# A change to a kernel

A Trainium2 kernel in raw Bass. Each change is traced through the code before it is run; then its result is given, and at the end why.

## The inputs

From the reference program:

~~~python
D_MODEL = 1024
BATCH = 1
SEQ = 256
DEPTH = 2
GRID_W = 64
CTX_LEN = 256
QBLK = 128
ROPE_THETA = 10000.0
EPS = 1e-6
NEG = -1e30
DH = 64
N_BRANCH = 4
BR_WIDTH = 8 * DH
H_A = 8
Q_LORA = 256
KV_LORA = 128
NOPE_A = 64
ROPE_A = 32
V_A = 64
H_B = 8
KV_B = 2
WINDOW = 128
H_C = 8
KH_MAX = 8
KW = 16
H_D = 8
KV_D = 2
D_FF = 256 * (-(-8 * D_MODEL // (3 * 256)))
MOD_CHUNKS = 6
IN_SPLITS = (
    ('a_cq', Q_LORA), ('a_ckv', KV_LORA), ('a_kr', ROPE_A),
    ('b_q', H_B * DH), ('b_k', KV_B * DH), ('b_v', KV_B * DH),
    ('c_q', H_C * DH), ('c_k', H_C * DH), ('c_v', H_C * DH),
    ('d_q', H_D * DH), ('d_k', KV_D * DH), ('d_v', KV_D * DH),
    ('gate', N_BRANCH * D_MODEL),
)
IN_COLS = sum(w for _, w in IN_SPLITS)
kernel_name = 'hybrid_gated_mixer_dit'
_drawn_inputs = setup_inputs
def setup_inputs(seed: int = 0) -> dict:
    key = jax.random.key(seed)
    ks = jax.random.split(key, 23)
    f32 = jnp.float32
    def nrm(k, shape, std):
        return jax.random.normal(k, shape, f32) * std
    def gain(k, n):
        return 1.0 + 0.05 * jax.random.normal(k, (DEPTH, n), f32)
    L = DEPTH
    return {
        'x': nrm(ks[0], (BATCH, SEQ, D_MODEL), 1.0),
        'c': nrm(ks[1], (BATCH, D_MODEL), 1.0),
        'ctx': nrm(ks[2], (BATCH, CTX_LEN, D_MODEL), 1.0),
        'c_ctx': nrm(ks[3], (D_MODEL,), 1.0),
        'w_mod': nrm(ks[4], (L, D_MODEL, MOD_CHUNKS * D_MODEL), 0.5 * D_MODEL ** -0.5),
        'b_mod': nrm(ks[5], (L, MOD_CHUNKS * D_MODEL), 0.02),
        'g_pre_mix': gain(ks[6], D_MODEL),
        'g_post_mix': gain(ks[7], D_MODEL),
        'g_pre_ffn': gain(ks[8], D_MODEL),
        'g_post_ffn': gain(ks[9], D_MODEL),
        'w_in': nrm(ks[10], (L, D_MODEL, IN_COLS), D_MODEL ** -0.5),
        'g_a_q': gain(ks[11], Q_LORA),
        'g_a_kv': gain(ks[12], KV_LORA),
        'w_a_uq': nrm(ks[13], (L, Q_LORA, H_A * (NOPE_A + ROPE_A)), Q_LORA ** -0.5),
        'w_a_ukv': nrm(ks[14], (L, KV_LORA, H_A * (NOPE_A + V_A)), KV_LORA ** -0.5),
        'sink_b': nrm(ks[15], (L, H_B), 0.5),
        'rpb_c': nrm(ks[16], (L, H_C, 2 * KH_MAX - 1, 2 * KW - 1), 0.2),
        'g_d_q': gain(ks[17], DH),
        'g_d_k': gain(ks[18], DH),
        'w_branch': nrm(ks[19], (L, N_BRANCH, BR_WIDTH, D_MODEL), BR_WIDTH ** -0.5),
        'w_out': nrm(ks[20], (L, D_MODEL, D_MODEL), D_MODEL ** -0.5),
        'w_ffn_in': nrm(ks[21], (L, D_MODEL, 2 * D_FF), D_MODEL ** -0.5),
        'w_ffn_out': nrm(ks[22], (L, D_FF, D_MODEL), D_FF ** -0.5),
    }
def setup_inputs(seed=0):
    import zlib
    import numpy as np
    out = dict(_drawn_inputs(seed))
    spreads = {}
    factors = {'g_pre_mix': 3.043,
     'g_post_ffn': 2.845,
     'g_a_q': 8.0,
     'g_a_kv': 4.893,
     'sink_b': 64.0,
     'rpb_c': 6.678,
     'g_d_q': 8.0,
     'g_d_k': 8.0}
    for name, (base, spread) in spreads.items():
        noise = np.random.default_rng([zlib.crc32(name.encode()), seed]).standard_normal(out[name].shape)
        drawn = base * np.exp(spread * noise) if base else spread * noise
        out[name] = jnp.asarray(drawn.astype(out[name].dtype))
    for name, factor in factors.items():
        out[name] = (out[name] * factor).astype(out[name].dtype)
    return out
~~~

## The kernel

This version passes the check below. Parts that the changes do not touch are left out, as marked.

~~~python
from contextlib import ExitStack
import math
import numpy as np
import concourse.bass as bass
from concourse import mybir
ALU = mybir.AluOpType
ACT = mybir.ActivationFunctionType
F32 = mybir.dt.float32
F32R = mybir.dt.float32r
AX_X = mybir.AxisListType.X
P = 128
DEPTH, D, SEQ, CTX, DFF, DH = 2, 1024, 256, 256, 2816, 64
NTOK = SEQ + CTX
KT = D // P
# ... lines 15 to 19 left out
DA = NOPE + ROPE
WIDTHS = (('a_cq', QL), ('a_ckv', KVL), ('a_kr', ROPE), ('b_q', 512), ('b_k', 128), ('b_v', 128),
          ('c_q', 512), ('c_k', 512), ('c_v', 512), ('d_q', 512), ('d_k', 128), ('d_v', 128), ('gate', 4 * D))
OFF = {}
for _n, _w in WIDTHS:
    OFF[_n] = sum(w for _, w in WIDTHS[:len(OFF)])
FT = DFF // P
PIECE = 512
W_RING = 5
L_RING = 4
EX_AFTER = 1000
PV_AFTER = 5000
# ... lines 32 to 37 stand in the diff
MOD0 = 16 * P
MOD0_POOL, MOD0_DVE = 2 * P, 11 * P
ROWS = 85
CONST = {}
# ... lines 42 to 45 left out
NFIRST, NKEPT, NCONST = CONST['power'][1], CONST['halves'][1], CONST['maskB'][1]
# ... lines 47 to 54 left out
QUARTER = 4 * NTOK
RAW_AT, P_AT, PN_AT, BT_AT = 0, 1536, 2560, 3584
FARENA = 4096
RINGS = {'acc': 3, 'raw': 3, 'rawk': 1, 'tmp': 2, 'fil': 2, 'gate': 8, 'Q': 2, 'K': 2, 'V': 2, 'S': 2, 'P': 2, 'Pn': 2, 'T': 1,
# ... lines 59 to 65 stand in the diff
    'yadd': ('y_added',), 'zadd': ('z_added',), 'hadd': ('h_added',), 'sums': ('first_sums',), 'sums_rest': ('sums_done',),
    'wide': ('stat_wide',), 'moment': ('moment_part', 'moment_part', 'moment_part', 'moment_part', 'moment_ready'),
    'pow': ('stat_rstd',), 'gmm': ('piece_used',), 'mstat': ('stat_mean', 'stat_rstd'),
    'stat': ('stat_sum', 'stat_mean', 'stat_rstd', 'stat_wide'),
# ... lines 70 to 72 left out
    'rope': ('rope_sin', 'rope_cos', 'roped'), 'qks': ('op_hi', 'op_lo'), 'vtr': ('v_turned',), 'vs': ('v_hi', 'v_lo'),
# ... lines 74 to 76 left out
    'tr': ('p_turned',), 'trs': ('pt_hi', 'pt_lo'), 'pv': ('pv_done',), 'ov': ('o_hi', 'o_lo'),
# ... lines 78 to 81 left out
class ModPlan:
    def __init__(self, p):
        self.p, self.owed, self.todo, self.per = p, 0.0, [], MOD_COLS // P
        self.fresh, self.free_after, self.layer, self.late = 0, None, 0, []
# ... lines 86 to 89 left out
        self.layer, self.owed = layer, 0.0
# ... lines 91 to 94 left out
        self.p.mods_done.append([key for kind, key, _ in self.p.steps if kind == 'modw'][-1])
    def weigh(self, key, j, sides):
        p, ring = self.p, 'mod1' if key[0] else 'mod'
# ... lines 98 to 109 left out
    def some(self, rate):
        first = True
        self.owed += rate
        while self.todo and self.todo[0][1][0] == self.layer and self.owed >= 1:
# ... lines 114 to 118 left out
            first = False
# ... lines 120 to 125 left out
        self.late = [(key, left - 1) for key, left in self.late]
# ... lines 127 to 140 left out
class Plan:
    def __init__(self):
        self.steps, self.tile = [], {}
        self.slot, self.freed, self.users = {}, {}, {r: [] for r in RINGS}
        self.kgen, self.last_main, self.before = {}, None, {}
        self.mod_after, self.mods_done = {}, []
        self.loads, self.lo, self.on_pool, self.made = [], {}, set(), set()
    def step(self, kind, key, **facts):
        self.steps.append((kind, key, facts))
        self.made.update((name, key) for name in SIGNALS[kind])
    def ready(self, ring):
        users, n = self.users[ring], RINGS[ring]
        return len(users) < n or self.made.issuperset(users[-n])
    def take(self, ring, key, *frees):
# ... lines 155 to 157 left out
        self.freed[ring, key] = users[-n] if len(users) >= n else ()
        users.append(frees)
    def gemm(self, key, pieces, src, kt_of, rows, n, frees, need=(), ring='acc'):
        self.take(ring, key, *frees)
        self.tile[key] = dict(pieces=pieces, src=src, kt=kt_of, rows=rows, n=n, need=need, ring=ring)
        out = []
# ... lines 164 to 169 stand in the diff
def build_plan():
    p = Plan()
    S = p.steps
    def norm_stat(nm, srcs, nh, dim, n, frees):
# ... lines 174 to 186 left out
        for k, ring, frees, c0, cols, n in members:
            p.take(ring, k, *frees)
            p.tile[k] = dict(group=key, ring=ring, rows=cols, n=n)
    def apply(nm, l, which, n, first, posts=None):
        posts = posts or {}
        for kt in range(KT + 1):
# ... lines 193 to 221 left out
    for kt in range(KT):
# ... lines 223 to 238 left out
    for l in range(DEPTH):
        last = l == DEPTH - 1
        nq = SEQ if last else NTOK
        ckv, kr, cq = (l, 'ckv'), (l, 'kr'), [(l, 'cq', 0), (l, 'cq', 1)]
        nm, first = (l, 'pre_mix'), ('first', l, 'mix')
# ... lines 244 to 256 left out
        def proj(name, key, n, c0=0, cols=P, halves=None, frees=(), need=None):
# ... lines 258 to 262 left out
        for b, j, heads in units:
            u = (l, b, j)
            kgen[u] = (l, b, 0) if b in 'BD' else u
            mine, first_head[u] = [], heads[0]
            for side, qt in [('x', 0), ('x', 1)] + ([] if last else [('c', 0)]):
                mine += [(u, h, side, qt) for h in heads]
            items += mine
            of_unit.append(mine)
# ... lines 271 to 274 left out
        def piece_cost(n, kts=4):
            return 3 * kts * n
        TURN = 4 * 256
# ... lines 278 to 286 stand in the diff
                p.take('raw', key, ('op_hi', key), ('op_lo', key))
                p.step('evac', key, rows=(0, rows), n=n)
                if kind == 'D':
# ... lines 290 to 314 left out
        def v_chain(key, gen, free, wide, make=None):
# ... lines 316 to 328 left out
        def projection(u):
            _, b, j = u
# ... lines 331 to 334 left out
            if b == 'A':
                key, qkey = (l, 'A', 'kv', j), (l, 'A', 'q', j)
                def kv():
                    S.extend(p.gemm(key, [dict(w='ukv', l=l, h=j)], 'ckv', lambda _: range(1), P, NTOK,
                                    [('op_lo', key), ('raw_ready', key)], {0: [('op_lo', ckv)]}))
                def kstore():
                    p.take('K', gen, kfree)
                    p.step('qks', key, src='acc', rows=(0, NOPE), n=NTOK, dst=('K', gen))
                qs = chain(qkey, 'A', nq, lambda: p.gemm(
# ... lines 344 to 350 stand in the diff
            done = 'op_lo' if b == 'C' else 'rawsq_ready' if b == 'D' else 'raw_ready'
            qkey, nkey, vkey = ((l, b, x, j) for x in 'qkv')
            qs = chain(qkey, b, nq, lambda: proj(low + '_q', qkey, nq, c0=j * P, halves=halves,
                                                 frees=[(done, qkey)]), 'Q', u, qfree, g=(l, 83))
            if gen != u and j:
                return qs
            ks = chain(nkey, b, NTOK, lambda: proj(low + '_k', nkey, NTOK, c0=own, frees=[(done, nkey)]),
                       'K', gen, kfree, g=(l, 84))
            vs = v_chain(vkey, gen, vfree, P, lambda: proj(low + '_v', vkey, NTOK, c0=own,
                                                           frees=[('raw_ready', vkey)]))
# ... lines 361 to 372 stand in the diff
            p.take('tab', (u, i), ('bias_full', (u, i)))
            p.step('tab', (u, i))
            p.step('bias', (u, i), l=l)
        def emit(item_no):
            k = item_no
            if 1 <= k <= len(items):
                if items[k - 1][0][1] == 'B':
# ... lines 380 to 404 left out
        def emit_pv(k):
            if 2 <= k < len(items) + 2 and (items[k - 2][2] == 'c' or items[k - 2][3] == 1):
                g = items[k - 2][:3]
                p.take('pv', g, ('o_lo', g))
                p.step('pv', g)
                p.step('ov', g)
        per = len(items) // 4
        def gate(dt, n):
# ... lines 413 to 440 stand in the diff
            def flush(self):
                while self.late:
                    self.late.pop(0)()
            def ready(self, owed):
                if not self.todo or owed < self.todo[0][0] / 2:
                    return False
                ring = self.todo[0][2]
                if ring and not p.ready(ring):
                    self.flush()
                return not ring or p.ready(ring)
            def piece(self):
                cost, make, _ = self.todo.pop(0)
                make()
                self.flush()
                while self.todo and not self.todo[0][0]:
                    self.late.append(self.todo.pop(0)[1])
                return cost
            def rest(self):
                while self.todo:
                    self.ready(math.inf)
                    self.piece()
                self.flush()
        fill = Filler()
        def base_cost(k):
            c = 0
            if k < len(items):
                both = items[k][0][1] != 'A'
                if not both or items[k][1] == first_head[items[k][0]]:
                    c += 3 * NTOK if items[k][2] == 'x' else 6 * CTX
            if 2 <= k < len(items) + 2:
                c += TURN
# ... lines 472 to 480 stand in the diff
                gone += c
            return out
        def levels(forced, work):
            lo, hi = 0, sum(forced) + work
            for _ in range(60):
                mid = (lo + hi) / 2
                lo, hi = (mid, hi) if sum(max(0, mid - f) for f in forced) < work else (lo, mid)
            return [max(0, lo - f) for f in forced]
        def run_slot(k, micro, owed):
            emit(k)
            spent, ex, pv, turn = 0, k >= len(items), False, 0
            if l == 0:
                mods.some(MOD_RATE[min(k // per, 3)])
            micro = list(micro)
            while micro or fill.ready(owed):
                more = fill.ready(owed)
                if micro and (not micro[0][0] or not more or turn == 0):
                    cost, make = micro.pop(0)
                    make()
                    if cost:
                        fill.flush()
                        turn = 1
                else:
                    cost, turn = fill.piece(), 0
                    owed -= cost
                spent += cost
# ... lines 507 to 521 left out
        fill.todo = [step for dt in range(AT_START[l]) for step in gate(dt, 0)]
# ... lines 523 to 529 left out
            p.step('stat', nm, srcs=srcs, nh=1, dim=dim, n=n)
        def latent_rstd(nm, n):
            p.take('acc', ('bc', nm), ('normed', nm))
            p.step('bcast', nm, n=n)
# ... lines 534 to 570 stand in the diff
        micros, kept, bias_at = [[] for _ in range(n_slots)], {}, {}
        at_item = 0
        for un, mine in enumerate(of_unit):
# ... lines 574 to 582 stand in the diff
            at_item += len(mine)
        forced = [base_cost(k) + sum(c for c, _ in micros[k]) for k in range(n_slots)]
        for n in range(4):
            a, b = n * per + 3 if n else 0, (n + 1) * per + 3
            if n == 0:
                fill.todo += [step for dt in range(AT_START[l], KT) for step in gate(dt, 0)]
            else:
                fill.todo += up(0, n - 1) + up(1, n - 1)
                for dt in range(KT):
                    fill.todo += gate(dt, n) + (up(dt + 2, n - 1) if dt + 2 < KT else [])
            quota, owed = levels(forced[a:b], sum(c for c, _, _ in fill.todo)), 0
            for k in range(a, b):
                if k in bias_at:
                    bias_steps(*bias_at[k])
                owed = run_slot(k, micros[k], owed + quota[k - a])
# ... lines 598 to 606 left out
        def output(nmo, l, which, pieces_of, src, kts, need, ends=False):
# ... lines 608 to 631 left out
        nm2, first = (l, 'pre_ffn'), ('first', l, 'ffn')
        ks = [(l, f) for f in range(2)]
# ... lines 634 to 673 left out
    p.step('mstat', nmf, nh=1, dim=D, n=SEQ, after=('first_sums', nmf))
    p.step('wide', nmf, n=SEQ, of=1)
    p.take('bc', ('bc', nmf), ('post_scaled', (nmf, KT - 1)))
    p.step('bcast', nmf, n=SEQ)
    for kt in range(KT):
        post(nmf, kt, SEQ)
    for tt in range(SEQ // P):
# ... lines 681 to 687 stand in the diff
                or what == 'first' and key[1] % 2:
            p.on_pool.add(key)
# ... lines 690 to 703 stand in the diff
    loads = [(at['split', use[i - L_RING]] if i >= L_RING else -1, 0, 'piece', key) for i, key in enumerate(use)]
    for ring, keys in zip(('mod', 'mod1'), mod_keys):
        for i, key in enumerate(keys):
            free = at[p.mod_after[key][0], p.mod_after[key][2]] if key in p.mod_after else 0
            if i >= RINGS[ring]:
                free = max(free, at['modw', keys[i - RINGS[ring]]])
            loads.append((free, 1, 'mod', key))
    loads += [(-0.5, 2, 'spill', kt) for kt in range(KT)]
    loads += [(at['gmul', (0, kt, 3)], 2, 'back', kt) for kt in range(KT)]
    p.loads = [(what, key) for _, _, what, key in sorted(loads, key=lambda v: v[:2])]
# ... lines 714 to 716 left out
def build(nc, x, c, ctx, c_ctx, w_mod, b_mod, g_pre_mix, g_post_mix, g_pre_ffn, g_post_ffn, w_in, g_a_q, g_a_kv,
          w_a_uq, w_a_ukv, sink_b, bias_rows, g_d_q, g_d_k, w_branch, w_out, w_ffn_in, w_ffn_out, consts, out):
    plan = build_plan()
    steps, tile = plan.steps, plan.tile
    weights = dict(w_in=w_in, w_mod=w_mod, w_branch=w_branch, w_out=w_out, w_ffn_in=w_ffn_in, w_ffn_out=w_ffn_out)
    count, total = {}, {}
    for kind, key, f in steps:
# ... lines 724 to 727 left out
    for what, key in plan.loads:
# ... lines 729 to 739 left out
    with ExitStack() as es:
        def sb(name, shape, dt=F32):
            return es.enter_context(nc.sbuf_tensor(name, shape, dt))
        sem = {name: es.enter_context(nc.semaphore(name)) for name in total}
        load_sem = [es.enter_context(nc.semaphore(f"load{k}")) for k in range(L_RING)]
# ... lines 745 to 758 left out
        U = [sb(f"U{a}", [P, KT, NTOK], F32R) for a in ('hi', 'lo')]
# ... lines 760 to 779 left out
        C = sb("C", [P, NKEPT])
# ... lines 781 to 786 left out
        par = sb("par", [P, DEPTH, ROWS])
# ... lines 788 to 823 left out
        def gate_tile(key):
            l, dt, _ = key
# ... lines 826 to 845 left out
        def operand(src, part, kt, n):
            if src == 'U':
                return U[part][:, kt, 0:n]
            at = {'cq': (CQ_HI, CQ_LO), 'ckv': (CKV_HI, CKV_LO), 'O': (O_HI, O_LO), 'M': (M_HI, M_LO),
                  'hid': (H_HI, H_LO)}[src][part] + (kt % 8 if src == 'O' else kt) * NTOK
            return z(at, n)
        def w_slice(key, part, kt):
# ... lines 853 to 856 left out
            cols = {'uq': DA, 'ukv': P}.get(pc['w'], pc.get('cols'))
# ... lines 858 to 860 left out
        def last_piece(key):
            of = tile[key].get('group', key)
# ... lines 863 to 880 left out
        def split_places(eng, key, f):
# ... lines 882 to 884 left out
            if f['src'] == 'acc':
                eng.wait_ge(sem['piece_used'], count['piece_used', last_piece(key)])
                src = acc(key)[r0:r1, 0:n]
            else:
                ready = 'roped' if ('roped', key) in count else 'normed'
                eng.wait_ge(sem[ready], count[ready, key])
                src = raw(key)[r0:r1, 0:n]
# ... lines 892 to 903 left out
        def pt_places(it, part):
            if it[2] == 'x':
                q0 = it[3] * P
# ... lines 907 to 919 left out
        def _(sp):
# ... lines 921 to 946 left out
            for what, key in plan.loads:
# ... lines 948 to 951 left out
                if what == 'back':
                    sp.wait_ge(sem['gate_mul'], count['gate_mul', (0, key, 3)])
                    sp.dma_start(H[:, key, :], h_kept[:, key, :]).then_inc(s_back, 16)
                    continue
                if what == 'mod':
# ... lines 957 to 959 left out
                    if key in plan.mod_after:
                        _, name, k_ = plan.mod_after[key]
# ... lines 962 to 970 left out
                done = load_sem[plan.slot['load', key]]
                l = pc['l']
                if pc['w'] == 'uq':
                    h = pc['h']
                    sp.dma_start(dst.rearrange("p (k m) -> p k m", k=2),
                                 w_a_uq[l, :, h * DA:(h + 1) * DA].rearrange("(k p) m -> p k m", p=P)).then_inc(done, 16)
                elif pc['w'] == 'ukv':
                    h = pc['h']
                    sp.dma_start(dst, w_a_ukv[l, :, h * P:(h + 1) * P]).then_inc(done, 16)
                else:
# ... lines 981 to 983 left out
                    for i, c0 in enumerate(pc['starts']):
                        sp.dma_start(dst.rearrange("p (k m) -> p k m", k=pc['nk'])[:, :, i * m:(i + 1) * m],
                                     w[r0:r0 + pc['nk'] * P, c0:c0 + m].rearrange("(k p) m -> p k m", p=P))\
                            .then_inc(done, 16)
            for tt in range(SEQ // P):
                sp.wait_ge(sem['out_copied'], count['out_copied', (tt, 1)])
                sp.dma_start(out[0, tt * P:(tt + 1) * P, :], Y[:, tt * D:(tt + 1) * D]).then_inc(s_out, 16)
# ... lines 991 to 993 left out
        def _(pool):
            for kind, key, f in steps:
# ... lines 996 to 1025 left out
                elif kind in ('yadd', 'zadd', 'hadd'):
                    nm, dt = key
                    n = f['n']
                    what, done = {'yadd': ('ysq', 'y_added'), 'zadd': ('zsq', 'z_added'), 'hadd': ('hz', 'h_added')}[kind]
                    pool.wait_ge(sem[what + '_done'], count[what + '_done', key])
                    pool.wait_ge(sem[what + '_done'], count[what + '_done', (nm, 0)])
                    if dt > 1:
                        pool.wait_ge(sem[done], count[done, (nm, dt - 1)])
                    a = sum_place(what, (nm, 0))[:, 0:n]
                    pool.tensor_tensor(a, a, sum_place(what, key)[:, 0:n], ALU.add).then_inc(sem[done], 1)
# ... lines 1036 to 1056 left out
                elif kind == 'split' and key in plan.on_pool:
# ... lines 1058 to 1060 left out
                    pool.wait_ge(sem['w_hi'], count['w_hi', key])
# ... lines 1062 to 1065 left out
                elif kind == 'gacc':
                    l, dt, n = key
                    pool.wait_ge(sem['gate_mul'], count['gate_mul', key])
                    if n == 1:
                        pool.wait_ge(sem['gate_mul'], count['gate_mul', (l, dt, 0)])
# ... lines 1071 to 1073 left out
                    pool.tensor_tensor(a, a, fil[:, plan.slot['fil', ('gate', key)], 0:f['n']],
                                       ALU.add).then_inc(sem['gate_acc'], 1)
# ... lines 1076 to 1083 left out
        def _(act):
            for kind, key, f in steps:
# ... lines 1086 to 1095 left out
                elif kind == 'split':
# ... lines 1097 to 1100 left out
                    act.activation(w_ring[:, plan.slot['w', key], 0, 0:sz], load_ring[:, plan.slot['load', key], 0:sz],
                                   ACT.Copy).then_inc(sem['w_hi'], 1)
# ... lines 1103 to 1115 left out
                        act.wait_ge(sem['piece_used'], count['piece_used', last_piece(('y', key))])
# ... lines 1117 to 1124 left out
                    act.wait_ge(sem['piece_used'], count['piece_used', last_piece(('y', key))])
# ... lines 1126 to 1131 left out
                elif kind == 'apA':
# ... lines 1133 to 1146 left out
                    act.activation(U[0][:, kt, 0:f['n']], u[:, 0:f['n']], ACT.Copy).then_inc(sem['ap_hi'], 1)
                elif kind in ('evac', 'evacsq'):
                    r0, r1 = f['rows']
                    n = f['n']
                    act.wait_ge(sem['piece_used'], count['piece_used', last_piece(key)])
                    src = acc(key)[r0:r1, 0:n]
                    if kind == 'evac':
                        for name, k_ in plan.freed.get(('raw', key), ()):
                            act.wait_ge(sem[name], count[name, k_])
                        act.activation(raw(key)[r0:r1, 0:n], src, ACT.Copy).then_inc(sem['raw_ready'], 1)
# ... lines 1157 to 1165 left out
                elif kind == 'vs':
# ... lines 1167 to 1169 left out
                    dst, src = v_places(key, f, 0)
                    act.activation(dst, src, ACT.Copy).then_inc(sem['v_hi'], 1)
                elif kind == 'tab':
# ... lines 1173 to 1176 left out
                    act.wait_ge(sem['par_done'], count['par_done', DEPTH - 1])
# ... lines 1178 to 1197 left out
                elif kind == 'trs':
# ... lines 1199 to 1201 left out
                    dst, src = pt_places(key, 0)
                    act.activation(dst, src, ACT.Copy).then_inc(sem['pt_hi'], 1)
                elif kind == 'ov':
                    act.wait_ge(sem['pv_done'], count['pv_done', key])
                    if key[0][1:] in (('C', 0), ('D', 0)):
                        done = ('up', (key[0][0], KT - 1, 'CD'.index(key[0][1])))
                        act.wait_ge(sem['piece_used'], count['piece_used', (done, 0)])
                    dst, src, _ = o_places(key)
                    act.activation(dst, src, ACT.Copy).then_inc(sem['o_hi'], 1)
                elif kind == 'gsig':
                    n = f['n']
                    act.wait_ge(sem['piece_used'], count['piece_used', last_piece(('gate', key))])
# ... lines 1214 to 1217 left out
                    act.activation(gate_tile(key)[:, 0:n], acc(('gate', key))[:, 0:n],
                                   ACT.Tanh, scale=0.5).then_inc(sem['gate_tanh'], 1)
# ... lines 1220 to 1225 left out
                elif kind == 'fsig':
                    n = f['n']
                    act.wait_ge(sem['piece_used'], count['piece_used', last_piece(('fa', key))])
# ... lines 1229 to 1237 left out
                elif kind == 'tout':
                    tt, half = key
# ... lines 1240 to 1244 left out
        def _(dve):
            for kind, key, f in steps:
# ... lines 1247 to 1271 left out
                elif kind == 'par':
                    dve.wait_ge(sem['par_turned'], count['par_turned', key])
                    dve.tensor_copy(par[:, key, :], acc(('par', key))[:, 0:ROWS]).then_inc(sem['par_done'], 1)
                elif kind == 'split' and key not in plan.on_pool:
# ... lines 1276 to 1278 left out
                    dve.wait_ge(sem['w_hi'], count['w_hi', key])
# ... lines 1280 to 1302 left out
                elif kind == 'modadd':
                    l, _ = key
# ... lines 1305 to 1311 left out
                    dve.wait_ge(sem['par_done'], count['par_done', l])
                    dve.tensor_tensor(mod[:, l, c0:c1, 0:ns],
                                      sums[:, 0:2 * (c1 - c0)].rearrange("p (c s) -> p c s", s=2)[:, :, 0:ns],
                                      par[:, l, c0:c1].unsqueeze(2).to_broadcast([P, c1 - c0, ns]),
                                      ALU.add).then_inc(sem['mod_ready'], 1)
# ... lines 1317 to 1331 left out
                elif kind in ('stat', 'mstat'):
# ... lines 1333 to 1337 left out
                        dve.wait_ge(sem[f['after'][0]], count[f['after']])
# ... lines 1339 to 1343 left out
                    dve.tensor_scalar(stat[:, 0, 0:m], sums[:, 0:m], 1.0 / f['dim'], EPS, ALU.mult,
                                      ALU.add).then_inc(sem['stat_mean'], 1)
# ... lines 1346 to 1352 left out
                elif kind == 'wide':
# ... lines 1354 to 1357 left out
                    dve.tensor_copy(wide[:, 0:f['n']].rearrange("p (m w) -> p m w", w=P),
                                    stat[:, f['of'], 0:m].unsqueeze(2).to_broadcast([P, m, P])).then_inc(sem['stat_wide'], 1)
                elif kind == 'moment':
# ... lines 1361 to 1363 left out
                    done = count['moment_part', key] - 4
                    r, a, h2 = stat[:, 1, 0:m], stat[:, 2, 0:m], stat[:, 5, 0:m]
                    dve.tensor_tensor(a, bank[5][:, 4:4 + m], r, ALU.mult).then_inc(sem['moment_part'], 1)
                    dve.wait_ge(sem['moment_part'], done + 1)
                    dve.scalar_tensor_tensor(out=a, in0=bank[5][:, 0:m], scalar=2.0, in1=a, op0=ALU.mult,
                                             op1=ALU.add).then_inc(sem['moment_part'], 1)
                    dve.wait_ge(sem['moment_part'], done + 2)
                    dve.tensor_tensor(a, a, r, ALU.mult).then_inc(sem['moment_part'], 1)
                    dve.wait_ge(sem['moment_part'], done + 3)
                    dve.tensor_tensor(h2, h2, a, ALU.add).then_inc(sem['moment_part'], 1)
                    dve.wait_ge(sem['moment_part'], done + 4)
                    dve.tensor_scalar(stat[:, 3, 0:m], h2, 1.0 / D, EPS, ALU.mult,
                                      ALU.add).then_inc(sem['moment_ready'], 1)
# ... lines 1377 to 1398 left out
                elif kind == 'apB':
# ... lines 1400 to 1402 left out
                    dve.tensor_tensor(U[1][:, kt, 0:n], fil[:, plan.slot['fil', ('ap', nm, kt)], 0:n],
                                      U[0][:, kt, 0:n].bitcast(F32), ALU.subtract).then_inc(sem['ap_lo'], 1)
                elif kind == 'post':
# ... lines 1406 to 1412 left out
                    dve.tensor_tensor(H[:, kt, 0:n], H[:, kt, 0:n], y, ALU.add).then_inc(sem['h_new'], 1)
# ... lines 1414 to 1433 left out
                elif kind == 'qks':
                    places = split_places(dve, key, f)
# ... lines 1436 to 1439 left out
                elif kind == 'vs':
                    dve.wait_ge(sem['v_hi'], count['v_hi', key])
                    dst, src = v_places(key, f, 1)
                    hi, _ = v_places(key, f, 0)
                    dve.tensor_tensor(dst, src, hi.bitcast(F32), ALU.subtract).then_inc(sem['v_lo'], 1)
                elif kind == 'bias':
# ... lines 1446 to 1450 left out
                    dve.scalar_tensor_tensor(
# ... lines 1452 to 1454 left out
                        op1=ALU.add).then_inc(sem['bias_full'], 1)
# ... lines 1456 to 1487 left out
                elif kind == 'trs':
                    dve.wait_ge(sem['pt_hi'], count['pt_hi', key])
                    dst, src = pt_places(key, 1)
                    hi, _ = pt_places(key, 0)
                    dve.tensor_tensor(dst, src, hi.bitcast(F32), ALU.subtract).then_inc(sem['pt_lo'], 1)
                elif kind == 'ov':
                    dve.wait_ge(sem['o_hi'], count['o_hi', key])
                    hi, src, lo = o_places(key)
                    dve.tensor_tensor(lo, src, hi.bitcast(F32), ALU.subtract).then_inc(sem['o_lo'], 1)
                elif kind == 'gmul':
                    l, dt, n_ = key
                    n = f['n']
                    dve.wait_ge(sem['gate_tanh'], count['gate_tanh', key])
                    dve.wait_ge(sem['piece_used'], count['piece_used', last_piece(('up', key))])
# ... lines 1502 to 1507 left out
                    dve.scalar_tensor_tensor(out=dst, in0=gate_tile(key)[:, 0:n], scalar=1.0,
                                             in1=acc(('up', key))[:, 0:n], op0=ALU.add,
                                             op1=ALU.mult).then_inc(sem['gate_mul'], 1)
# ... lines 1511 to 1522 left out
                elif kind == 'fh':
                    n = f['n']
                    dve.wait_ge(sem['ffn_silu'], count['ffn_silu', key])
                    dve.wait_ge(sem['piece_used'], count['piece_used', last_piece(('fb', key))])
# ... lines 1527 to 1532 left out
        def _(pe):
# ... lines 1534 to 1538 left out
            for kind, key, f in steps:
# ... lines 1540 to 1542 left out
                elif kind == 'par':
                    for name, k_ in plan.freed['acc', ('par', key)]:
                        pe.wait_ge(sem[name], count[name, k_])
                    pe.transpose(acc(('par', key))[:, 0:ROWS], rows[0:ROWS, key, :], ident[0:ROWS, 0:ROWS])\
                        .then_inc(sem['par_turned'], 1)
                elif kind == 'xin':
                    if key == 0:
                        pe.wait_ge(s_x, 32)
                    for name, k_ in plan.freed['acc', ('xin', key)]:
                        pe.wait_ge(sem[name], count[name, k_])
                    for tt in range(NTOK // P):
# ... lines 1554 to 1577 stand in the diff
                        pe.wait_ge(sem['c_done'], 1)
                    for c0 in range(MOD0_DVE // P, MOD0 // P):
                        ins = pe.matmul(mod0_bank[:, 2 * c0:2 * c0 + 2], mod0_w[:, key, c0 * P:(c0 + 1) * P],
# ... lines 1581 to 1626 left out
                elif kind == 'sums':
                    for j, what in enumerate(f['what']):
                        done = {'ysq': 'y_added', 'hz': 'h_added', 'zsq': 'z_added'}[what]
                        pe.wait_ge(sem[done], count[done, (key, KT - 2)])
# ... lines 1631 to 1645 left out
                elif kind == 'gmm':
# ... lines 1647 to 1654 left out
                    pe.wait_ge(sem['w_hi'], count['w_hi', key])
                    pe.wait_ge(sem[plan.lo[key]], count[plan.lo[key], key])
# ... lines 1657 to 1659 left out
                    ins.then_inc(sem['piece_used'], 1)
# ... lines 1661 to 1672 left out
                elif kind == 'rot':
# ... lines 1674 to 1676 left out
                    ready = 'normed' if f['normed'] else 'raw_ready'
                    pe.wait_ge(sem[ready], count[ready, key])
# ... lines 1679 to 1689 left out
                elif kind == 'sc':
                    u, h, side, qt = key
                    pe.wait_ge(sem['op_lo'], count['op_lo', (u[0], 'A', 'q', u[2])])
                    pe.wait_ge(sem['op_lo'], count['op_lo', (u[0], 'A', 'kv', u[2])])
# ... lines 1694 to 1706 left out
                elif kind == 'sc2':
                    u, _, side, qt = key
# ... lines 1709 to 1719 left out
                    for t in range(1 if side == 'x' else 2):
                        qs = slice(qt * P, (qt + 1) * P) if side == 'x' else slice(SEQ + t * P, SEQ + (t + 1) * P)
                        ks = slice(0, NTOK) if side == 'x' else slice(SEQ, NTOK)
# ... lines 1723 to 1763 left out
                elif kind == 'tout':
                    tt, half = key
# ... lines 1766 to 1773 left out
def constant_table():
# ... lines 1775 to 1778 left out
    def rope(d, rows_):
        half = d // 2
# ... lines 1781 to 1824 left out
def kernel(**inputs):
# ... lines 1826 to 1829 left out
    for name in _INS:
# ... lines 1831 to 1833 left out
        args.append(nc.dram_tensor(f"in_{name}", a.shape, mybir.dt.from_np(a.dtype), kind="ExternalInput").ap())
    arrays["in_consts"] = constant_table()
    args.append(nc.dram_tensor("in_consts", (P, NCONST), F32, kind="ExternalInput").ap())
# ... lines 1837 to 1840 left out
~~~

## The check

Each version is built for the chip and then run in the instruction-level simulator with its race detector on. The run must end, and the outputs must be finite and agree with the reference within bounds. A version can fail by a data race, a semaphore race, a deadlock, NaN or inf, wrong values, a read of memory that it has not written, or a refusal by the build. The simulator fills memory that was never written with NaN and refuses most reads of bytes that still belong to an earlier tile.

## Change 1, to the kernel above

~~~diff
--- before.py
+++ after.py
@@ -32,6 +32,10 @@
 MOD_RATE = (0.2, 0.8, 1.6, 0.9)
 MOD_COST = {'modw': (0, 0.96, 1.93), 'modsum': (0, 0.3, 0.3)}
 MOD_US = 1.2
+SET_PLACES = {('A', 9): (0, 0, 0, .34, .34, .34, .4, .7, .7), ('B', 7): (0, .1, .2, .35, .35, .6, .7),
+              ('D', 9): (0, .1, .2, .3, .3, .45, .55, .75, .8),
+              ('D', 24): (0, 0, 0, 0, 0, .17, .17, .17, .17, .17, .17, .34, .34, .34, .34, .51, .51, .51, .51, .51, .68, .68, .84,
+                          .84)}
 AT_START = (3, 4)
 AHEAD = 4
 MOD_COLS = 256
@@ -59,7 +63,7 @@
          'PT': 2, 'pv': 1, 'w': W_RING, 'load': L_RING, 'merge': 1, 'spare': 1, 'bc': 2, 'bias': 2, 'tab': 2, 'small': 2, 'mod': 2, 'mod1': 4}
 SIGNALS = {
     'xin': ('xin_turned', 'xin_done'), 'cin': ('c_sig', 'c_silu', 'c_turned', 'c_done'),
-    'par': ('par_turned', 'par_done'), 'mm': ('piece_used',), 'split': ('w_hi',),
+    'par': ('par_turned', 'par_done'), 'mm': ('piece_used',), 'mm_a': (), 'mm_b': ('piece_used',), 'split': ('w_hi',),
     'mod0': ('mod0_mult', 'mod0_pool', 'mod0_dve', 'mod0_pe'), 'mod0sum': ('mod0_sum',), 'init': (),
     'modw': ('mod_first', 'mod_acc'), 'modsum': ('mod_sum',), 'modadd': ('mod_ready',), 'coef': ('coef_ready',),
     'sq': ('sq_done',), 'sqmm': ('sq_summed',), 'ysq': ('ysq_done',), 'zsq': ('zsq_done',), 'hz': ('hz_done',),
@@ -164,6 +168,8 @@
         for j, _ in enumerate(pieces):
             out.append(('mm', (key, j), {}))
         return out
+def halved(steps):
+    return [(kind, key, {}) for _, key, _ in steps for kind in ('mm_a', 'mm_b')]
 def win_pieces(l, name, c0, cols=P, halves=None):
     starts = [OFF[name] + h * DH for h in halves] if halves else [OFF[name] + c0]
     return [dict(w='w_in', l=l, row=4 * j, nk=4, cols=cols, starts=starts) for j in range(2)]
@@ -278,9 +284,9 @@
         def pieces_then(make, cost, count=2):
             steps = []
             def first():
-                steps.extend(make())
+                steps.extend(halved(make()))
                 S.append(steps.pop(0))
-            return [(cost, first)] + [(cost, lambda: S.append(steps.pop(0)))] * (count - 1)
+            return [(cost / 2, first)] + [(cost / 2, lambda: S.append(steps.pop(0)))] * (2 * count - 1)
         def chain(key, kind, n, make, ring, gen, free, rows=P, g=None):
             out = pieces_then(make, piece_cost(n, 2), 1) if kind == 'A' else pieces_then(make, piece_cost(n))
             def evac():
@@ -344,7 +350,7 @@
                     qkey, [dict(w='uq', l=l, h=j)], 'cq', lambda _: range(2), DA, nq, [('raw_ready', qkey)],
                     {0: [('op_lo', cq[1]), ('op_lo', cq[0])]}), 'Q', u, qfree, rows=DA)
                 vs = v_chain(key, gen, vfree, DH)
-                return [qs[0], (piece_cost(NTOK, 1), kv), qs[1], vs[0], (0, kstore), qs[2], vs[1], qs[3], vs[2]]
+                return [*qs[:3], (piece_cost(NTOK, 1), kv), vs[0], (0, kstore), qs[3], vs[1], qs[4], vs[2]]
             low = b.lower()
             halves = [j, j + 4] if b in 'BD' else None
             own = j * P if b == 'C' else 0
@@ -361,12 +367,12 @@
             if b == 'C':
                 return ks + qs + vs
             if b == 'B':
-                return ks[:3] + qs[:2] + [ks[3], qs[2]] + vs[:3] + [qs[3], ks[4], vs[3], qs[4], vs[4]]
-            k0, k1, k_raw, k_sum, k_norm, k_rot, k_store = ks
-            q0, q1, q_raw, q_sum, q_norm, q_rot, q_store = qs
-            v0, v1, v_raw, v_turn, v_store = vs
-            return [k0, k1, k_raw, q0, k_sum, q1, q_raw, k_norm, v0, v1, v_raw, q_sum, k_rot, q_norm, k_store, v_turn,
-                    q_rot, q_store, v_store]
+                return ks[:5] + qs[:4] + [ks[5], qs[4]] + vs[:5] + [qs[5], ks[6], vs[5], qs[6], vs[6]]
+            k_raw, k_sum, k_norm, k_rot, k_store = ks[4:]
+            q_raw, q_sum, q_norm, q_rot, q_store = qs[4:]
+            v_raw, v_turn, v_store = vs[4:]
+            return ks[:4] + [k_raw, *qs[:2], k_sum, *qs[2:4], q_raw, k_norm, q_sum] + vs[:4] \
+                + [v_raw, q_norm, k_rot, k_store, v_turn, q_rot, q_store, v_store]
         def bias_steps(u, i):
             if i == 0:
                 p.take('bias', u, ('scores', last_item[u]))
@@ -413,28 +419,32 @@
             k = (l, dt, n)
             steps = []
             def first():
-                steps.extend(p.gemm(('gate', k), [dict(w='w_in', l=l, row=4 * j, nk=4, cols=P,
-                                                       starts=[OFF['gate'] + n * D + dt * P]) for j in range(2)],
-                                    'U', lambda j: range(4 * j, 4 * j + 4), P, nq, [('gate_tanh', k)], ring='merge'))
+                steps.extend(halved(p.gemm(
+                    ('gate', k), [dict(w='w_in', l=l, row=4 * j, nk=4, cols=P, starts=[OFF['gate'] + n * D + dt * P])
+                                  for j in range(2)],
+                    'U', lambda j: range(4 * j, 4 * j + 4), P, nq, [('gate_tanh', k)], ring='merge')))
                 S.append(steps.pop(0))
             def sig():
                 p.take('gate', k, ('gate_mul', k))
                 p.step('gsig', k, n=nq)
-            return [(piece_cost(nq), first, 'merge'), (piece_cost(nq), lambda: S.append(steps.pop(0)), None), (0, sig, None)]
+            return [(piece_cost(nq) / 2, first, 'merge')] + [(piece_cost(nq) / 2, lambda: S.append(steps.pop(0)), None)] * 3 \
+                + [(0, sig, None)]
         def up(dt, n):
             k = (l, dt, n)
             end = items[(n + 1) * per - 1][:3]
+            steps = []
             def first():
-                S.extend(p.gemm(('up', k), [dict(w='w_branch', l=l, b=n, row=0, nk=4, cols=P, starts=[dt * P])],
-                                'O', lambda _: range(4 * n, 4 * n + 4), P, nq, [('gate_mul', k)],
-                                {0: [('o_lo', end)]}))
+                steps.extend(halved(p.gemm(('up', k), [dict(w='w_branch', l=l, b=n, row=0, nk=4, cols=P, starts=[dt * P])],
+                                           'O', lambda _: range(4 * n, 4 * n + 4), P, nq, [('gate_mul', k)],
+                                           {0: [('o_lo', end)]})))
+                S.append(steps.pop(0))
             def mul():
                 if n:
                     p.take('fil', ('gate', k), ('gate_acc', k))
                 p.step('gmul', k, n=nq)
                 if n:
                     p.step('gacc', k, n=nq)
-            return [(piece_cost(nq), first, 'acc'), (0, mul, None)]
+            return [(piece_cost(nq) / 2, first, 'acc'), (piece_cost(nq) / 2, lambda: S.append(steps.pop(0)), None), (0, mul, None)]
         class Filler:
             def __init__(self):
                 self.todo, self.late = [], []
@@ -472,9 +482,9 @@
                 if items[k - 2][2] == 'c' or items[k - 2][3] == 1:
                     c += 12 * SEQ if items[k - 2][2] == 'x' else 6 * SEQ
             return c
-        def spread_over(micro, slots):
+        def spread_over(micro, slots, of):
             whole, gone, out = sum(c for c, _ in micro), 0, [[] for _ in range(slots)]
-            places = {5: (0, .3, .3, .6, .7), 7: (0, .2, .2, .4, .55, .75, .8)}.get(len(micro))
+            places = SET_PLACES.get((of, len(micro)))
             for i, (c, make) in enumerate(micro):
                 at = places[i] * slots if places else (gone + c / 2) * (slots - .5) / whole
                 out[min(slots - 1, int(at))].append((c, make))
@@ -534,37 +544,40 @@
         def latent_store(k, nm, n, col, dst):
             p.step('gn', k, bc=nm, n=n, g=(l, col))
             p.step('qks', k, src='raw', rows=(0, P), n=n, dst=dst)
+        def gate_piece():
+            fill.piece()
+            fill.piece()
         latent(ckv, NTOK)
         p.take('rawk', kr, ('op_hi', kr), ('op_lo', kr))
         p.step('evac', kr, rows=(0, DA), n=NTOK)
         latent_sum(ckv, [ckv], KVL, NTOK)
         latent(cq[0], nq)
-        fill.piece()
+        gate_piece()
         latent_rstd(ckv, NTOK)
         latent(cq[1], nq)
         latent_sum(cq[1], cq, QL, nq)
         latent_store(ckv, ckv, NTOK, 82, ('ckv', 0))
-        fill.piece()
+        gate_piece()
         latent_rstd(cq[1], nq)
         p.take('acc', ('rot', kr), ('rope_sin', kr))
         p.step('rot', kr, rows=DA, t='A', normed=False)
         fill.flush()
-        fill.piece()
+        gate_piece()
         if l:
-            fill.piece()
+            gate_piece()
             fill.flush()
         for t, k in enumerate(cq):
             latent_store(k, cq[1], nq, 80 + t, ('cq', t))
         p.take('tmp', ('rope', kr), ('roped', kr))
         p.step('rope', kr, rows=DA, t='A')
         p.step('qks', kr, src='raw', rows=(NOPE, DA), n=NTOK, dst=('kr', 0))
-        fill.piece()
+        gate_piece()
         if l:
-            fill.piece()
+            gate_piece()
         fill.flush()
         for cost, micro in projection((l, 'A', 0)):
             if cost == TURN:
-                fill.piece()
+                gate_piece()
             micro()
         fill.rest()
         n_slots = len(items) + 3
@@ -574,9 +587,9 @@
             if un + 1 < len(units):
                 u2 = (l, *units[un + 1][:2])
                 micro = projection(u2)
-                if len(micro) > 7 or u2[1] == 'A':
+                if len(micro) > 9 or u2[1] == 'A':
                     kept[at_item + len(mine) - 1] = [micro.pop()[1]]
-                micros[at_item:at_item + len(mine)] = spread_over(micro, len(mine))
+                micros[at_item:at_item + len(mine)] = spread_over(micro, len(mine), u2[1])
                 if units[un + 1][0] == 'C':
                     for i in range(2):
                         bias_at[at_item + len(mine) - 2 + i] = (u2, i)
@@ -681,7 +694,7 @@
         for half in range(2):
             p.take('acc', ('tout', tt, half), ('out_copied', (tt, half)))
             p.step('tout', (tt, half))
-    use = [key for kind, key, _ in S if kind in ('mm', 'gmm')]
+    use = [key for kind, key, _ in S if kind in ('mm', 'mm_a', 'gmm')]
     for key in use:
         what = key[0][0]
         if what not in ('gate', 'up', 'y', 'fa', 'fb', 'first') or what == 'gate' and key[0][1][0] == 0 \
@@ -690,14 +703,17 @@
         p.lo[key] = 'w_lo_pool' if key in p.on_pool else 'w_lo_dve'
         p.take('load', key, (p.lo[key], key))
         p.take('w', key, ('piece_used', key))
-    order, done, first = [], 0, 0
+    order, done, first, used = [], 0, 0, set()
     for st in S:
-        if st[0] in ('mm', 'gmm', 'mstat'):
-            while done < min(len(use), first + AHEAD):
+        if st[0] in ('mm', 'mm_a', 'gmm', 'mstat'):
+            while done < min(len(use), first + AHEAD) and (
+                    done <= first or done < W_RING or use[done - W_RING] in used):
                 order.append(('split', use[done], {'raises': (p.lo[use[done]],)}))
                 done += 1
             first += st[0] != 'mstat'
         order.append(st)
+        if 'piece_used' in SIGNALS[st[0]]:
+            used.add(st[1])
     p.steps = order
     at = {(kind, key): i for i, (kind, key, _) in enumerate(order)}
     mod_keys = [[key for kind, key, _ in order if kind == 'modw' and key[0][0] == l] for l in range(DEPTH)]
@@ -1554,24 +1570,28 @@
                         at = tt * D + key * P
                         ins = pe.transpose(acc(('xin', key))[:, tt * P:(tt + 1) * P], Y[:, at:at + P], ident)
                     ins.then_inc(sem['xin_turned'], 1)
-                elif kind == 'mm':
+                elif kind in ('mm', 'mm_a', 'mm_b'):
                     t, j = key
                     g = tile[t]
                     m, n = g['rows'], g['n']
-                    if j == 0:
-                        for name, k_ in plan.freed[g['ring'], t]:
-                            pe.wait_ge(sem[name], count[name, k_])
-                    for name, k in (g['need'].get(j, ()) if g['need'] else ()):
-                        pe.wait_ge(sem[name], count[name, k])
                     kts = list(g['kt'](j))
+                    if kind != 'mm_b':
+                        if j == 0:
+                            for name, k_ in plan.freed[g['ring'], t]:
+                                pe.wait_ge(sem[name], count[name, k_])
+                        for name, k in (g['need'].get(j, ()) if g['need'] else ()):
+                            pe.wait_ge(sem[name], count[name, k])
+                        pe.wait_ge(sem['w_hi'], count['w_hi', key])
+                        pe.wait_ge(sem[plan.lo[key]], count[plan.lo[key], key])
                     lastp = j == len(g['pieces']) - 1
-                    pe.wait_ge(sem['w_hi'], count['w_hi', key])
-                    pe.wait_ge(sem[plan.lo[key]], count[plan.lo[key], key])
-                    for i, kt in enumerate(kts):
+                    half = (len(kts) + 1) // 2
+                    run = {'mm': range(len(kts)), 'mm_a': range(half), 'mm_b': range(half, len(kts))}[kind]
+                    for i in run:
                         ins = three(acc(t)[0:m, 0:n], [w_slice(key, a, i) for a in range(2)],
-                                    [operand(g['src'], a, kt, n) for a in range(2)], j == 0 and i == 0,
+                                    [operand(g['src'], a, kts[i], n) for a in range(2)], j == 0 and i == 0,
                                     lastp and i == len(kts) - 1)
-                    ins.then_inc(sem['piece_used'], 1)
+                    if kind != 'mm_a':
+                        ins.then_inc(sem['piece_used'], 1)
                 elif kind == 'mod0':
                     pe.wait_ge(mod0_load[key], 16)
                     if key == 0:
~~~

### Trace

1. Hunks in order.
   - `SET_PLACES`: a table of slot fractions keyed by branch and micro count.
   - `SIGNALS`: adds `mm_a` with no signal and `mm_b` with `piece_used`.
   - `halved`: turns each `mm` step into an `mm_a`/`mm_b` pair on the same key.
   - `pieces_then`: 2*count entries at half cost.
   - A, B and D micro lists: re-indexed.
   - `gate` (ring `merge`) and `up` (ring `acc`): halved.
   - `spread_over`: takes the branch letter.
   - `gate_piece`: two `fill.piece()` calls.
   - Kept threshold: 7 becomes 9.
   - `use`, and the split lookahead with the set `used`: rings `w` (5) and `load` (4).
   - PE `mm` handler: run ranges, waits and the increment.

2. PE handler. `win_pieces` gives `nk=4`, so half = (4+1)//2 = 2; `mm_a` runs i=0,1 and `mm_b` runs i=2,3. `uq` has two K-tiles, so half = 1 and each part runs one. `up` has `range(4 * n, 4 * n + 4)`, also 2+2. Would a one-tile piece leave `mm_b` empty and `ins` stale? `ukv` has `range(1)`, but `kv()` extends `S` with `p.gemm(...)` directly, without `halved`, so it stays `mm`. The question closes.

3. Accumulation flags. The start argument is `j == 0 and i == 0`, true only in `mm_a` of piece 0. The stop argument is `lastp and i == len(kts) - 1`, true only in `mm_b` of the last piece. Operands use `kts[i]` and the weight slice uses i, the same pairs as before. Can another group run between the halves and clear the bits? By the Trainium skill's PSUM page, the clear covers the output's own bank and quadrants. An intervening group harms the sum only in the same bank; the open group holds its `acc` or `merge` slot until its frees are signalled, and the next taker waits through `plan.freed`. Values hold.

4. Semaphores. `mm_a` waits for the slot, `need`, `w_hi` and `lo`; `mm_b` waits for none of these. It follows `mm_a` on the same PE queue and reads the other columns of the same `w` slot, whose waits have already passed. `piece_used` rises once per piece, in `mm_b`. The TensorE page says that matmuls complete in program order, so a count taken in step order stays valid. The counting lines (724 to 727) are left out; `SIGNALS['mm_b']` supplies the name.

5. Micro list lengths.
   - A: q has 2+3 = 5 entries. `[*qs[:3], kv, vs[0], kstore, qs[3], vs[1], qs[4], vs[2]]` is 10; one is popped as kept, leaving 9, and `('A', 9)` has 9 values.
   - B, q only: 4+3 = 7, matching `('B', 7)`. Full B is 5+4+2+5+5 = 21, and all of `ks[0..6]`, `qs[0..6]`, `vs[0..6]` appear once.
   - D, q only: 4+5 = 9, not above 9, so not popped, just as the old 7 was not. Full D is 9+9+7 = 25, popped to 24. `('D', 24)` counts 5+6+4+5+2+2 = 24.
   No index overruns and no step is lost.

6. D order. New: k halves, `k_raw`, q piece 0, `k_sum`, q piece 1, `q_raw`, `k_norm`, `q_sum`, v halves, `v_raw`, `q_norm`, `k_rot`, `k_store` and so on. Each chain keeps its internal order. `q_sum` moves ahead of the v pieces and `q_norm` ahead of `k_rot`; `k_norm` still precedes `q_sum`, and `q_norm` precedes `q_rot`. Their bodies are left out.

7. Filler supply before the slots. A gate is four non-zero entries plus a zero-cost `sig`, which moves to `late`. With l=0, 3 gates give 12 halves, hence 6 `gate_piece` calls. The printed calls are 4, plus one per `cost == TURN` in the A projection. With l=1, 4 gates give 8 calls: 4 + 2 + the TURN entries. Two TURN entries fit both. Could a halved cost now equal TURN = 1024 and pop an empty list? `piece_cost(512, 2)/2` is 1536, `piece_cost(256, 2)/2` is 768 and kv is 1536. None equals 1024.

8. Ring `merge`, one slot. The next gate's `mm_a` waits for the previous `gate_tanh`, while `sig` may be flushed just after `mm_a` in plan order. Does this lock? ACT's `gsig` waits on `piece_used` of the previous gate's last `mm_b`, already ahead on PE. It may sit behind a split on ACT, so the splits need checking.

9. `w` ring. Split i overwrites the slot of piece i-5 and needs its `piece_used`. Pieces may now be open while others start. An early split on ACT could wait on an `mm_b` that comes later on PE, and block an ACT step PE needs. Past the first five splits (`done < W_RING`), the new guard admits a lookahead split only when `use[done - W_RING] in used`. The exception `done <= first` forces the current piece's own split. It would lock only if five later pieces started while one was open. Filler and micro cost pieces alternate through `turn`. The C spread puts the halves at slots 0,0,1,1,2,2,2,3,3,4,4,5, so a split piece closes in the next slot. At l=0 the filler averages 24 pieces over 24 slots. Five starts within one gap is not shown. `used` is filled at `mm_b`, `mm` and `gmm`, so the guard tracks the right event.

10. `load` ring. Loads are issued by the position of `at['split', use[i - L_RING]]`, and every key in `use` gets a split before its own first half, since `done <= first` lets the loop run at least to `first`. Key lookups hold.

11. `acc` ring, three slots, with `up` left open. `up` frees its slot by `gate_mul`, which needs its `mm_b`. If three further `acc` takes are emitted by micros before that `mm_b`, the third waits on `gate_mul` while PE has `mm_b` behind it: a deadlock. Can this happen? The filler side is protected: starting `up` asks `p.ready('acc')`. The micro side has no such check. An `up` half stays open when `owed` drops below half of its cost at the end of a slot. With full D, slot 0 takes one gemm and slot 1 another; whether `k_sum` is a third `acc` take is in lines left out.

12. Following step 11 further: the alternation resumes filler after each costed micro whenever `owed >= 1536` (3072/2) at n=512, and the second half has ring `None`, so nothing but `owed` can hold it. Quotas from `levels` can be near zero in the two heavy slots of the full D set, so an open `up` spanning them is conceivable. It also needs the remainder to fall just there, in the quarter's mix of 16 gate pieces to 8 `up` pieces. The printed lines neither produce nor exclude it.

13. `ov` for C0 waits on `(('up', (l, KT-1, 0)), 0)`. C0's first output comes at k = 2*per+3, the first slot of the next quarter, and `up(7, 0)` stands before the last two gates in the list. `piece_used` for that key still exists through `mm_b`. The order holds with margin.

14. Weighing. Counts, ranges, flags, lengths and the filler supply all close. The riskiest new accesses are `mm_b` running later with no wait of its own, closed by the waits in `mm_a` on the same queue, and the weight slot, closed by `use[done - W_RING] in used`. The one remaining danger is a schedule deadlock through an open `up` in `acc`, possible but not shown. A pass is forecast, with deadlock as the alternative.

Verdict before the run: it passes the check (chance of passing: 77 in 100).

### Result

The version deadlocked.

~~~text
DeadlockException: Deadlock detected!
simulate(): machine quiescent with 6 timeline(s) still parked — deadlock:
  Core 0: ACT waits for PE, PE waits for ACT.
  Core 0: ACT is stuck at I-7160 (Activation, kernel.py:1117): piece_used (Sem128) is 397 and must be >= 400. PE I-24143 (Matmult, kernel.py:1554) would add 1, but comes 12 instructions after I-24131, where PE is stuck; 242 more instructions would add to it.
  Core 0: PE is stuck at I-24131 (EventSemaphore, just before kernel.py:1552): w_hi (Sem117) is 398 and must be >= 399. ACT I-7160 (Activation, kernel.py:1117) would add 1, but ACT is stuck at it; 241 more instructions would add to it.
  Core 0: SP is stuck at I-1276 (DMACopy, kernel.py:1001): w_lo_pool (Sem119) is 172 and must be >= 173. PL I-3286 (TensorTensor, kernel.py:1080) would add 1, but comes 1 instruction after I-3285, where PL is stuck; 35 more instructions would add to it.
  Core 0: DVE is stuck at I-13317 (EventSemaphore, just before kernel.py:1298): w_hi (Sem117) is 398 and must be >= 401. ACT I-7160 (Activation, kernel.py:1117) would add 1, but ACT is stuck at it; 241 more instructions would add to it.
  Core 0: PL is stuck at I-3285 (EventSemaphore, just before kernel.py:1080): w_hi (Sem117) is 398 and must be >= 399. ACT I-7160 (Activation, kernel.py:1117) would add 1, but ACT is stuck at it; 241 more instructions would add to it.
~~~

## Trying a fix

Step 9's lock, likely through step 12's starved filler: ACT's split 399 needs `piece_used` 400, PE's start needs `w_hi` 399, and one piece is open past five later starts. `Filler.ready` must let a begun piece close whatever `owed` is; step 11's open `up` closes too.

~~~diff
--- before.py
+++ after.py
@@ -448,10 +448,10 @@
         class Filler:
             def __init__(self):
-                self.todo, self.late = [], []
+                self.todo, self.late, self.open = [], [], False
             def flush(self):
                 while self.late:
                     self.late.pop(0)()
             def ready(self, owed):
-                if not self.todo or owed < self.todo[0][0] / 2:
+                if not self.todo or not self.open and owed < self.todo[0][0] / 2:
                     return False
                 ring = self.todo[0][2]
@@ -461,4 +461,5 @@
             def piece(self):
                 cost, make, _ = self.todo.pop(0)
+                self.open = not self.open
                 make()
                 self.flush()
~~~

Every filler piece is two costed entries, so `open` is true exactly between its halves. `run_slot` then puts at most one costed micro between them and ends no slot with one open. `owed` may fall below zero by about a half and is repaid in later slots. A micro half open over a slot's end still lets filler pieces start; the quotas recounted from the printed costs stay below five starts. Left-out lines could still hide another lock. Chance of passing: 85 in 100.

The patched version passed the check.

The patched version passes and was not run on a chip. The patch cures the fault and keeps the halves, but gives up `owed` as a bound on a second half. "below zero by about a half" is wrong: a first half may start with `owed` at half its cost, so after both halves `owed` can reach minus one and a half times the cost of one half. The quota recount guessed at left-out lines. Micro halves have no such rule; `done <= first` still skips the guard.

## Why change 1 failed

A split waits for its slot's last user to finish, and ACT's queue is strict FIFO by the PSUM page of the Trainium skill. The fifth later piece takes the open piece's slot, and on PE its wait for `w_hi` stands before the open piece's `mm_b`, so no piece may stay open while five later ones start. The message does not name the open piece; that it was a filler piece is borne out by the patch, which changes only when filler halves run. The rest of the rule comes from the code's own semaphore waits. In the original kernel one `mm` step ran a whole piece, so none stayed open. A chip would hang too (not run).

The trace in hindsight. Step 9 had the right ring and condition, then dropped it with "Five starts within one gap is not shown", leaning on an average of 24 pieces over 24 slots. An average bounds no single gap. The printed code showed how a gap grows: `levels` returns `max(0, lo - f)`, so heavy slots get little or no quota, and when `more` is false micros run unalternated. A full projection of B, C or D has six pieces.

Step 9 did name the exception, `done <= first`, which bypasses `use[done - W_RING] in used`; step 14 left it out, called the weight slot closed by that guard, and so wrongly named the open `up` in `acc` as the one remaining danger. Steps 9 and 11 also placed the micros only by layer 0's six slots per unit: the last layer has no `c` items, so a unit of two heads has four slots, and `.17 * 4` falls in slot 0 as well, which puts both the k and the q gemm of a full D set there. Step 13 is one slot early: with two heads per unit the first `qt` 1 item of C0 is item `2 * per + 2`, so `emit_pv` reaches it at `2 * per + 4`; its conclusion stands.

Step 12 found the `owed` starvation but applied it only to the `acc` ring. The message shows the `w` ring; the `acc` deadlock of step 11 was not shown by this run, and the patched version also resumes an open `up` after at most one costed micro.

To carry over. When a step that holds a ring slot is split in two and other steps may come between, count the most ring takes that can fall between the halves, over all the schedule slots that the gap may span, compare that count with the ring's size, and check whether the lookahead guard has an arm that skips it.
